# A change to a kernel

A Trainium2 kernel in Tile. Each change is traced through the code before it is run; then its result is given, and at the end why.

## The inputs

From the reference program:

~~~python
D_MODEL = 1024
BATCH = 1
SEQ = 256
DEPTH = 1
HEAD_DIM = 64
FOX_HEADS = 8
DIFF_HEADS = 4
FOX_WIDTH = FOX_HEADS * HEAD_DIM
DIFF_WIDTH = DIFF_HEADS * 2 * HEAD_DIM
MIX_WIDTH = FOX_WIDTH + DIFF_WIDTH
IN_WIDTH = 3 * FOX_WIDTH + FOX_HEADS + 3 * DIFF_WIDTH
D_FF = ((8 * D_MODEL // 3 + 255) // 256) * 256
BLOCK_Q = 128
EPS = 1e-6
PLE_DIM = 256
SGU_CHUNK = 128
SGU_GROUPS = 8
SGU_WIDTH = D_MODEL
SGU_GROUP_DIM = SGU_WIDTH // SGU_GROUPS
ATT_HEADS = 16
ATT_WIDTH = ATT_HEADS * HEAD_DIM
MOBA_BLOCK = 256
MOBA_TOPK = 3
Q_CHUNK = 64
REL_BUCKETS = 32
REL_MAX_DIST = 1024
D_FF_2 = 4 * D_MODEL
SPLITS = (SGU_WIDTH, SGU_WIDTH, ATT_WIDTH, ATT_WIDTH, ATT_WIDTH, D_MODEL, D_MODEL)
IN_COLS = sum(SPLITS)
_gather_blocks = jax.vmap(jax.vmap(lambda blocks, idx: blocks[idx]))
_drawn_inputs = setup_inputs
def setup_inputs(seed=0):
    out = dict(first_inputs(seed))
    for name, value in second_inputs(seed + 1).items():
        if name != "x":
            out[name + "_2"] = value
    return out
def setup_inputs(seed=0):
    import zlib
    import numpy as np
    out = dict(_drawn_inputs(seed))
    spreads = {}
    factors = {'ln1_g': 8.0,
     'ln2_g': 8.0,
     'b_f': 8.0,
     'fox_qk_g': 8.0,
     'diff_qk_g': 8.0,
     'diff_lam': 3.128,
     'diff_norm_g': 25.732,
     'ln_v_g_2': 41.912,
     'ln_v_b_2': 64.0,
     'norm_ple_g_2': 200.0,
     'norm_mix_g_2': 8.0,
     'b_sgu_spatial_2': 8.0,
     'rel_bias_2': 27.093,
     'norm_ffn_g_2': 8.0,
     'p_2': 8.0,
     'w_ple_gate_2': 8.0,
     'w_ple_proj_2': 8.0}
    for name, (base, spread) in spreads.items():
        noise = np.random.default_rng([zlib.crc32(name.encode()), seed]).standard_normal(out[name].shape)
        drawn = base * np.exp(spread * noise) if base else spread * noise
        out[name] = __import__('jax').numpy.asarray(drawn.astype(out[name].dtype))
    for name, factor in factors.items():
        out[name] = (out[name] * factor).astype(out[name].dtype)
    return out
~~~

## The kernel

This version passes the check below. Parts that the changes do not touch are left out, as marked.

~~~python
import math
from contextlib import ExitStack
import numpy as np
import concourse.bass as bass
import concourse.tile as tile
from concourse import mybir
from concourse._compat import with_exitstack
F32 = mybir.dt.float32
F32R = mybir.dt.float32r
I32 = mybir.dt.int32
AF = mybir.ActivationFunctionType
ALU = mybir.AluOpType
AX = mybir.AxisListType
P = 128
D = 1024
KT = 8
NT = 2
FF1 = 2816
NB1 = FF1 // 256
FF2 = 4096
NB2 = FF2 // 512
EPS = 1e-6
NEG = -1e30
LAM_INIT = 0.8 - 0.6 * math.exp(-0.3 * 0)
_PF = {}
# ... lines 26 to 30 left out
PF_W = _n
_PC = {}
# ... lines 33 to 39 left out
PC_W = _n
# ... lines 41 to 47 left out
    m = [(n, u) for n in ("dk", "fv", "dv") for u in range(2)] + [("wo1", h, cb) for h in range(2) for cb in range(2)]
    m.append(("pp",))
    a = ad(0) + ad(1) + ad(2)
    for i, p in reversed(list(enumerate(ORDER))):
        m[p:p] = a[2 * i:2 * i + 2]
    o += m
    def ffn(n, nb, nd):
        gu = lambda b: [("g" + n, b, 0), ("g" + n, b, 1)]
        dn = lambda b: [("d" + n, b, h) for h in range(nd)]
        r = gu(0) + gu(1)
        for b in range(2, nb):
            r += dn(b - 2) + gu(b)
        return r + dn(nb - 2) + dn(nb - 1)
    f = ffn("1", NB1, 1)
    for i, k in enumerate(ad(3)):
        f.insert(12 + 4 * i, k)
    o += f
    for hf in range(2):
        for n in ("v", "q", "k"):
            o += [(n, hf, 0), (n, hf, 1)]
    for n in ("zv", "zu", "ga", "gb"):
        for hf in range(2):
            o += [(n, hf, 0), (n, hf, 1)]
    o += [("wo2", h, cb) for h in range(2) for cb in range(2)]
    o += ffn("2", NB2, 2)
    o += [("pg", hf, h) for hf in range(2) for h in range(2)]
    return o
A1_FIRST, WARM = True, (20, 4, 4, 2)
ON_DVE = ()
ORDER = (3, 6, 6, 8, 9, 11)
PARAMS = ((0.2, 0.8, 2.5, 3, 3, 0.6, 1.5, 1, 0.1, 0.3),
          (0, 0.2, 0.5, 4, 3, 0.3, 1.5, 2, 0, 0.8),
          (0.15, 2, 1, 5, 3, 2, 2, 2, -0.5, 0.3),
          (0.05, 1.0, 2.5, 5, 4, 2, 1.5, 1, 0.05, 0.3),
          (0, 2, 2, 4, 0.5, 0.3, 1, 2, -1.2, 0.3))
SLACK, FILL, LEAD, ROOM, CALM, RAWS, HOT, HALVES, PESLACK, ESLACK = range(10)
SMALL = {1: 8, 2: 6, 4: 16, 8: 4, 32: 4}
class Pace:
    def __init__(self):
        self.t = {}
        self.ready = {}
        self.last = {}
    @staticmethod
    def cells(ap):
        st = ap.ap[0][0]
        o = ap.offset % st if st else ap.offset
        dims = [d for d in ap.ap[1:] if d[1] > 1 and d[0]]
        starts = [o]
        for s, n in dims[:-1]:
            starts = [b + s * i for b in starts for i in range(n)]
        span = dims[-1][0] * (dims[-1][1] - 1) if dims else 0
        name = ap.tensor.name
        return {(name, c) for b in starts for c in range(min(b, b + span) // P, max(b, b + span) // P + 1)}
    def when(self, *aps):
        return max((self.ready.get(c, 0.0) for ap in aps for c in self.cells(ap)), default=0.0)
    def put(self, aps, end):
        for ap in aps:
            for c in self.cells(ap):
                self.ready[c] = end
            self.touch(ap, end)
    def touch(self, ap, end):
        n = ap.tensor.name
        self.last[n] = max(self.last.get(n, 0.0), end)
class Paced:
    def __init__(self, pace, key, engine, cost):
        self.pace, self.key, self.engine, self.cost = pace, key, engine, cost
        pace.t[key] = 0.0
    def __getattr__(self, op):
        f = getattr(self.engine, op)
        def g(*a, **k):
            r = f(*a, **k)
            isap = lambda v: hasattr(v, "tensor") and hasattr(v, "ap")
            outs = [v for v in (k.get("out", a[0] if a else None), k.get("accum_out")) if v is not None]
            ins_ = [v for v in list(a[1:]) + [v for n, v in k.items() if n not in ("out", "accum_out")] if isap(v)]
            ins_ = [v for v in ins_ if isinstance(getattr(v.tensor, "name", None), str)]
            p = self.pace
# ... lines 124 to 131 left out
def _cols(ap):
    n = 1
    for m in ap.shape[1:]:
        n *= m
    return n
def _cost_pe(op, out, ins_, k):
    if op == "transpose":
        return 0.15, 0.107
    lhsT, rhs = k["lhsT"], k["rhs"]
    n = _cols(rhs) / 2400
    if lhsT.dtype == F32:
        n *= 4
        if lhsT.shape[-1] <= 32:
            n /= 4
    return 0.15, max(n, 0.053 if lhsT.shape[-1] <= 64 else 0.107)
def _cost_act(op, out, ins_, k):
    return 0.15, 0.055 + _cols(ins_[0]) / 1200 + (0.22 if k.get("accum_out") is not None else 0.0)
def _cost_dve(op, out, ins_, k):
    return 0.1, 0.07 + max([_cols(out)] + [_cols(v) for v in ins_]) / 960
def _cost_pool(op, out, ins_, k):
    if op == "dma_start":
        return 2.0, 1.1
    return 0.15, 0.5 if k.get("op") == ALU.pow else 0.25
def _cost_dma(op, out, ins_, k):
    return 2.0, _cols(out) * 128 * 4 / 355e3
@with_exitstack
def body(ctx, tc, ins, out):
    nc = tc.nc
    sb = ctx.enter_context(tc.tile_pool(name="sb", bufs=1))
    ps = ctx.enter_context(tc.tile_pool(name="ps", bufs=4, space=bass.MemoryType.PSUM))
    dr = ctx.enter_context(tc.tile_pool(name="dr", bufs=1, space=bass.MemoryType.DRAM))
    E = mybir.EngineType
    ctx.enter_context(tc.manual_schedule(engines={E.PE, E.Activation, E.DVE, E.SP, E.Pool}))
    pace = Pace()
    V = Paced(pace, "DVE", nc.vector, _cost_dve)
    S = Paced(pace, "ACT", nc.scalar, _cost_act)
    G = Paced(pace, "POOL", nc.gpsimd, _cost_pool)
    T = Paced(pace, "PE", nc.tensor, _cost_pe)
    Q = Paced(pace, "DMA", nc.sync, _cost_dma)
    clock = pace.t
    def psA(name):
        return ps.tile([P, 512], F32, tag="A", name=name)
    bfree = []
    st = {"dma": 0, "proc": 0, "part": 0, "used": 0, "hot": 0, "first": None, "phase": 0, "paced": False, "idle": False}
    def psB(name):
        if st["paced"]:
            bfree.sort()
            clock["PE"] = max(clock["PE"], bfree.pop(0))
        return ps.tile([P, 512], F32, tag="B", name=name)
    def free(pt):
        bfree.append(pace.last[pt.tensor.name])
    def slab(name, dt=F32):
        return sb.tile([P, 1024], dt, tag="s", bufs=12, name=name)
    def half(name, dt=F32):
        return sb.tile([P, 512], dt, tag="w", bufs=11, name=name)
    def small(name, w):
        return sb.tile([P, w], F32, tag=f"sm{w}", bufs=SMALL.get(w, 12), name=name)
# ... lines 189 to 202 left out
    NRAW, NSP = 3, 4
    raws, parts, handlers = {}, {}, {}
    live, ring, wfree = [], [], []
    def load_to(n):
        while st["dma"] < min(n, len(order)):
# ... lines 208 to 212 left out
            else:
                raw = sb.tile([P, 2048], F32, tag="raw", bufs=NRAW, name=f"raw{i}")
# ... lines 215 to 220 left out
    def split(wh, wl, raw, a, b):
        if st["paced"] and a == 0:
            wfree.sort()
            clock["ACT"] = max(clock["ACT"], wfree.pop(0))
        S.activation(wh[:, a:b], raw[:, a:b], AF.Copy)
        V.tensor_tensor(wl[:, a:b], raw[:, a:b], wh[:, a:b].bitcast(F32), op=ALU.subtract)
    def process():
# ... lines 228 to 234 left out
        else:
            if c == 0:
                assert len(live) < NSP, (k, live)
                parts[k] = [sb.tile([P, 2048], F32R, tag=q, bufs=NSP, name=f"{q}{i}") for q in ("wh", "wl")]
# ... lines 239 to 252 left out
    def can_process():
        if st["proc"] == len(order):
            return False
        k = order[st["proc"]]
        if k[0] == "ad":
            return on_dve(*k[1:3]) or k[3] == 1 or slot()()
        return k[0] == "a1" or st["part"] or len(live) < NSP
    def use(k, ahead=False, h=1, first=None):
        st["first"] = first
        while place[k] > st["proc"] or (place[k] == st["proc"] and st["part"] <= h):
            process()
        if not ahead:
            st["used"] = max(st["used"], place[k])
        return parts[k]
    def done(k):
        if k in live:
            live.remove(k)
            wfree.append(clock["PE"] + 0.1)
    side = []
    seq = [0]
    def run(gen, rank=1):
        seq[0] += 1
        side.append([rank, seq[0], gen, ()])
        side.sort(key=lambda e: e[:2])
        advance(side[[e[2] for e in side].index(gen)])
    def par(n):
        return PARAMS[st["phase"]][n]
    def on(*aps, slack=None):
        return lambda: pace.when(*aps) <= clock["PE"] + (par(SLACK) if slack is None else slack)
    def onp(*aps):
        return lambda: pace.when(*aps) <= clock["PE"] + par(PESLACK)
    def slot(n=1):
        return lambda: sum(f <= clock["PE"] + par(SLACK) for f in bfree) >= n
    def flag(*names):
        return lambda: all(n in flags for n in names)
    def idle():
        return st["idle"]
# ... lines 290 to 303 left out
    def raw_here():
        r = raws[st["proc"]]
        return pace.when(*(r if isinstance(r, list) else [r[:, :src[st["proc"]][1]]])) <= clock["PE"] + par(RAWS)
    def ahead():
        return sum(k[0] != "ad" for k in order[st["used"] + 1:st["proc"]]) + (0.5 if st["part"] else 0)
    def pe_only():
        return order[st["proc"]][0] == "ad" and not on_dve(*order[st["proc"]][1:3])
    def on_dve(s, q):
        return s == 3 or (s, q) in ON_DVE
# ... lines 313 to 325 left out
    def until(*conds):
        n = 0
        while not all(c() for c in conds):
            st["idle"] = True
            if not tick():
                clock["PE"] += 0.1
            st["idle"] = False
            n += 1
            assert n < 1000, ("stuck", [e[:3] for e in side], flags, bfree, clock)
    flags = set()
    pf = sb.tile([P, PF_W], F32, name="pf")
# ... lines 337 to 340 left out
    for t in range(NT):
        xt = sb.tile([P, D], F32, name=f"x{t}")
# ... lines 343 to 345 left out
    pc = sb.tile([P, PC_W], F32, name="pc")
    bias_t = sb.tile([P, 4096], F32, tag="bias", name="bias1")
    al = bias_t[:, 0:1280].rearrange("p (h k) -> p h k", k=256)
    def pfs(name, i=0, w=None):
        a, b = _PF[name]
        return pf[:, a + i:(b if w is None else a + i + w)]
    def pcs(name):
        a, b = _PC[name]
        return pc[:, a:b]
    ident = pfs("ident")
    ones = sb.tile([P, P], F32, name="ones")
    V.memset(ones, 1.0)
    def mm3(acc, a, b, start, stop):
        (ah, al_), (bh, bl) = a, b
        T.matmul(acc, lhsT=ah, rhs=bh, start=start, stop=False)
        T.matmul(acc, lhsT=al_, rhs=bh, start=False, stop=False)
        T.matmul(acc, lhsT=ah, rhs=bl, start=False, stop=stop)
    mhalf = sb.tile([P, 32], F32, name="mhalf")
    G.memset(mhalf, -0.5)
    def rsqrt(ss, w, inv, name):
        a = small(name + "a", w)
        y = small(name + "y", w)
        G.tensor_scalar(a, ss, inv, EPS, op0=ALU.mult, op1=ALU.add)
        G.tensor_tensor(y, a, mhalf[:, 0:w], op=ALU.pow)
        return y
    def rsqrt_steps(ss, w, inv, y, name):
        a = small(name + "a", w)
        q = small(name + "q", w)
        V.tensor_scalar(a, ss, 0.5 * inv, 0.5 * EPS, op0=ALU.mult, op1=ALU.add)
        yield
        V.tensor_scalar(y.bitcast(I32), a.bitcast(I32), -0.5, float(0xDF3759DF - (1 << 32) - (1 << 22)),
# ... lines 377 to 385 left out
    def zipped(*gens):
        gens = list(gens)
        while gens:
            for g in list(gens):
                try:
                    next(g)
                except StopIteration:
                    gens.remove(g)
    def hT_tiles(name):
        both = sb.tile([P, KT, 512], F32R, tag="hT", name=f"{name}b")
        hi, lo = both[:, :, 0:256], both[:, :, 256:512]
        return [(hi[:, :, t * P:(t + 1) * P], lo[:, :, t * P:(t + 1) * P]) for t in range(NT)], hi, lo, both
    def tr4(src, n, name):
        pt = psB(name)
        for j in range(n):
            T.transpose(pt[:, j * P:(j + 1) * P], src[:, j * P:(j + 1) * P], ident)
        return pt
    def split_act(pt, n, hi, lo, k0, scale=None):
        s = pt[:, :n * P].rearrange("p (k t) -> p k t", t=P)
        h, l = hi[:, k0:k0 + n, :], lo[:, k0:k0 + n, :]
        if scale is None:
            S.activation(h, s, AF.Copy)
            V.tensor_tensor(l, s, h.bitcast(F32), op=ALU.subtract)
        else:
            S.activation(h, s, AF.Copy, scale=scale)
            V.scalar_tensor_tensor(l, s, scale, h.bitcast(F32), op0=ALU.mult, op1=ALU.subtract)
    def sumsq(xt, name):
        ss = small(name + "ss", 1)
        junk = slab(name + "j")
        S.activation(junk, xt, AF.Square, accum_out=ss)
        return ss
    cond = sb.tile([P, 8], F32, name="cond")
    S.activation(cond, pfs("c"), AF.Silu)
    condz = sb.tile([P, KT, 32], F32, name="condz")
    V.memset(condz, 0.0)
    V.tensor_copy(condz[:, :, 0:1], cond.unsqueeze(2))
    bp1 = sb.tile([P, 8], F32, name="bp1")
    V.tensor_scalar(bp1, pfs("bsc"), 1.0, None, op0=ALU.add)
    sc1 = sb.tile([P, KT], F32, name="sc1")
    sh1 = sb.tile([P, KT], F32, name="sh1")
# ... lines 426 to 442 left out
    def keep_warm(n):
        for _ in range(n):
            T.matmul(warm[:, 0:P], lhsT=ones, rhs=ones, start=True, stop=True)
# ... lines 446 to 449 left out
    for t in range(NT):
        ss = sumsq(x[t], f"n1{t}")
        rx.append(rsqrt(ss, 1, 1.0 / D, f"n1{t}"))
        xn1.append(slab(f"xn1{t}"))
    if not A1_FIRST:
        process()
    keep_warm(WARM[1])
    def scale_x(t, a, b):
        V.tensor_scalar(xn1[t][:, a:b], x[t][:, a:b], rx[t], None, op0=ALU.mult)
# ... lines 459 to 476 left out
    def modulate2(j):
        pt = pts1.pop(j)
        full = half(f"full{j}")[:, :256]
        S.activation(hh1[:, j, :], pt[:, :256], AF.Identity, scale=sc1[:, j:j + 1], bias=sh1[:, j:j + 1])
        S.activation(full, pt[:, :256], AF.Identity, scale=sc1[:, j:j + 1], bias=sh1[:, j:j + 1])
        V.tensor_tensor(hl1[:, j, :], full, hh1[:, j, :].bitcast(F32), op=ALU.subtract)
    fgh = sb.tile([P, 64], F32R, name="fgh")
    fgl = sb.tile([P, 64], F32R, name="fgl")
    modulate(0)
    use(("ko", 0), first=lambda: modulate2(0))
    for t in range(NT):
        S.activation(xn1[t][:, P:D], x[t][:, P:D], AF.Copy, scale=rx[t])
    for j in range(KT):
        wh, wl = use(("ko", j))
        for p in range(3):
            for cb in range(3):
                c = slice(cb * 512, cb * 512 + 512)
                for t in range(NT):
                    T.matmul(accs[cb][t], lhsT=hT[t][p // 2][:, j, :], rhs=(wh, wl, wh)[p][:, c],
# ... lines 496 to 513 left out
    def piece(acc, x_, k, u, first, last, a=0):
        for j in range(4):
            wh, wl = use(k, h=j // 2)
            kt = u * 4 + j
            c = slice(j * 512 + a, j * 512 + a + acc.shape[-1])
            mm3(acc, (x_[0][:, kt, :], x_[1][:, kt, :]), (wh[:, c], wl[:, c]), first and j == 0, last and j == 3)
            if j < 3:
                tick()
    def proj(key, dst_fn, nflag=None):
        for t in range(NT):
            acc = psA("".join(map(str, key)) + f"_{t}")
            for u in range(2):
                if nflag:
                    halves(nflag, hT, t, u)
                piece(acc, hT[t], key + (u,), u, u == 0, u == 1)
                if t == NT - 1:
                    done(key + (u,))
                if u == 1:
                    run(dst_fn(t, acc), 0)
                tick()
    def head_sq(u, ss, name):
        sq = half(f"{name}sq")
        S.activation(sq, u, AF.Square)
        V.tensor_reduce(ss, sq.rearrange("p (h d) -> p h d", d=64), axis=AX.X, op=ALU.add)
    def head_scale(u, r):
        u3 = u.rearrange("p (h d) -> p h d", d=64)
        V.tensor_tensor(u3, u3, r.unsqueeze(2).broadcast_to([P, 8, 64]), op=ALU.mult)
    def rev(ap):
        n = ap.shape[-1]
        return bass.AP(ap.tensor, ap.offset + n - 1, [list(ap.ap[0]), [-1, n]])
# ... lines 544 to 579 left out
    def copy_T(pt, name):
        o = half(name + "pT")
        S.activation(o, pt, AF.Copy)
        return o
    HG = (((0, 2, 4, 6), (1, 3, 5, 7)), ((0, 2), (1, 3), (4, 6), (5, 7)))
    groups = [0]
    def calm():
        return max(clock["ACT"], clock["DVE"]) <= clock["PE"] + par(CALM)
    def room():
        return groups[0] < par(ROOM)
    def attention(qT, kT, bias, extra, row, vt, vflag, dst, name):
        state = {}
        def pair(t, n, heads):
            yield slot(2), room, calm
            groups[0] += 2
            nm = f"{name}{t}{n}"
            for q, sp in enumerate(scores(qT, kT, heads, t, extra, nm)):
                run(group(t, sp, heads[q], f"{nm}{q}"))
# ... lines 598 to 627 left out
        def launch():
            for t in range(NT):
                state[t] = {"rs": small(f"{name}{t}rs", 8), "n": len(HG[t])}
                for n in range(0, len(HG[t]), 2):
                    run(pair(t, n, HG[t][n:n + 2]))
        launch()
    fss = sb.tile([P, 32], F32, name="fss")
    dss = sb.tile([P, 32], F32, name="dss")
# ... lines 636 to 639 left out
    def evac_heads(dst, acc):
        S.activation(dst, acc, AF.Copy)
    def sum_heads(u, ss, name):
        sq = half(f"{name}sq")
        S.activation(sq, u, AF.Square)
        return lambda: V.tensor_reduce(ss, sq.rearrange("p (h d) -> p h d", d=64), axis=AX.X, op=ALU.add)
    gains = {}
    for n in ("foxg", "diffg"):
        g = sb.tile([P, 2], F32, name=n)
# ... lines 649 to 651 left out
    R = half("R", F32R)[:, 0:256]
    selr = sb.tile([P, 8], F32R, name="selr")
    cq = sb.tile([P, 16], F32, name="cq")
    vv = [slab(f"vv{t}") for t in range(NT)]
    mixed = [slab(f"mixed{t}") for t in range(NT)]
    def log_forget(z, e, lf):
        s2, sq, acc = (sb.tile([P, 16], F32, name=f"lg{i}") for i in range(3))
        V.tensor_scalar(s2, e, 2.0, None, op0=ALU.add)
# ... lines 660 to 662 left out
        V.tensor_tensor(s2, s2, e, op=ALU.mult)
        yield
        V.tensor_tensor(sq, s2, s2, op=ALU.mult)
# ... lines 666 to 671 left out
        V.scalar_tensor_tensor(acc, acc, 2.0, s2, op0=ALU.add, op1=ALU.mult)
        V.tensor_scalar(z, z, 0.0, None, op0=ALU.min)
# ... lines 674 to 678 left out
    def heads_T(u, r, gname, dst, i, name):
# ... lines 680 to 686 left out
        for t in range(NT):
            yield on(pts[t])
            S.activation(dst[i][:, :, t * P:(t + 1) * P], pts[t].rearrange("p (a t) -> p a t", t=P), AF.Copy,
                         scale=gains[gname][:, i:i + 1])
            free(pts[t])
    def finish(*gens):
        for g in gens:
            for _ in g:
                pass
    lf = half("lf")[:, 0:256].rearrange("p (t h) -> p t h", h=P)
    G.memset(lf, 0.0)
    def fox_prep(pg):
# ... lines 699 to 713 left out
        z, na, e = (sb.tile([P, 16], F32, name=f"ls{i}") for i in range(3))
        yield on(pz[:, 0:16])
        S.activation(z, pz[:, 0:16], AF.Copy)
        free(pz)
        fr = small("fr", 32)
        c1 = rsqrt_steps(fss, 32, 1.0 / 64, fr, "fx")
        for _ in range(4):
            next(c1)
        V.tensor_scalar(na, z, 0.0, 2.0, op0=ALU.min, op1=ALU.mult)
        V.tensor_tensor(na, na, z, op=ALU.subtract)
# ... lines 724 to 731 left out
        for i in range(2):
            yield from heads_T(fu, fr, "foxg", fqkT, i, "fx")
        for t in range(NT):
            sum_heads(du[t][:, 0:512], dss[:, t * 8:t * 8 + 8], f"df{t}")()
# ... lines 736 to 755 left out
    def dk_heads(t, acc):
        yield on(acc)
        evac_heads(du[t][:, 512:1024], acc)
        sum_heads(du[t][:, 512:1024], dss[:, 16 + t * 8:24 + t * 8], f"dk{t}")()
        flags.add(f"dk{t}")
    nlam = sb.tile([P, 1], F32, name="nlam")
    def lam():
        yield
        lamb = small("lamb", 8)
        lv = pcs("lam").rearrange("p (a d) -> p a d", d=64)
        lp = half("lp")[:, 0:128].rearrange("p (a d) -> p a d", d=64)
        V.tensor_tensor(lp[:, 0, :], lv[:, 0, :], lv[:, 1, :], op=ALU.mult)
        V.tensor_tensor(lp[:, 1, :], lv[:, 2, :], lv[:, 3, :], op=ALU.mult)
        V.tensor_reduce(lamb[:, 0:2], lp, axis=AX.X, op=ALU.add)
        S.activation(lamb[:, 2:4], lamb[:, 0:2], AF.Exp)
        V.scalar_tensor_tensor(nlam, lamb[:, 2:3], LAM_INIT, lamb[:, 3:4], op0=ALU.add, op1=ALU.subtract)
        V.tensor_scalar(nlam, nlam, -1.0, None, op0=ALU.mult)
    def diff_qk():
        yield flag("dk0", "dk1", "fox_qk"), on(dss)
        r = small("dr", 32)
        finish(rsqrt_steps(dss, 32, 1.0 / 64, r, "df"))
        dqkT.extend(slab(f"dqkT{i}").rearrange("p (a t) -> p a t", t=256) for i in range(2))
        for i in range(2):
            yield from heads_T(du, r, "diffg", dqkT, i, "df")
        flags.add("diff_qk")
    def fox_row(t):
        c = cq[:, t * 8:t * 8 + 8].rearrange("p (a b) -> p b a", b=2)
        return lambda heads: c[:, heads[0] % 2, heads[0] // 2:heads[0] // 2 + len(heads)]
    def fox_start():
        yield flag("fox_qk", "fox_c")
        attention(fqkT[0], fqkT[1], lambda h, nk: al[:, 4, 256 - nk:256], (selr, R), fox_row,
                             lambda k: vv[k][:, 0:512], "fv1", [m[:, 0:512] for m in mixed], "fa")
    def keep(dst, kflag, scale=None):
        def f(t, acc):
            yield on(acc)
            if scale is None:
                S.activation(dst(t), acc, AF.Copy)
            else:
                S.activation(dst(t), acc, AF.Copy, scale=scale[t])
            flags.add(f"{kflag}{t}")
        return f
    dstate = {}
    def diff_group(t, n, h0, gs):
# ... lines 799 to 810 left out
        yield on(e[1], slack=par(ESLACK))
# ... lines 812 to 814 left out
        for j in range(gs):
            c = slice(j * nk, (j + 1) * nk)
            V.tensor_scalar(e[1][:, c], e[1][:, c], r[1][:, j:j + 1], None, op0=ALU.mult)
            V.scalar_tensor_tensor(e[0][:, c], e[0][:, c], r[0][:, j:j + 1], e[1][:, c], op0=ALU.mult, op1=ALU.add)
# ... lines 819 to 840 left out
        sq = half(f"dsq{t}")
        S.activation(sq, pv, AF.Square)
        ss = small(f"dss{t}", 4)
        V.tensor_reduce(ss, sq.rearrange("p (h d) -> p h d", d=P), axis=AX.X, op=ALU.add)
        r = rsqrt(ss, 4, 1.0 / P, f"dn{t}")
        V.tensor_scalar(r, r, 1.0 - LAM_INIT, None, op0=ALU.mult)
        V.tensor_tensor(mixed[t][:, 512:1024].rearrange("p (h d) -> p h d", d=P), pv.rearrange("p (h d) -> p h d", d=P),
# ... lines 848 to 855 left out
    def diff():
        yield flag("diff_qk")
        for t in range(NT):
            gs = 4 // (t + 1)
            dstate[t] = {"n": 4 // gs}
            for n, h0 in enumerate(range(0, 4, gs)):
                run(diff_group(t, n, h0, gs))
    mT = []
    def fox_out():
        for t in range(NT):
            yield flag("fa0", "fa1"), onp(mixed[t][:, 0:512]), slot()
            mT.append((slab(f"mTh{t}", F32R).rearrange("p (k t) -> p k t", t=P),
                       slab(f"mTl{t}", F32R).rearrange("p (k t) -> p k t", t=P)))
            pt = tr4(mixed[t][:, 0:512], 4, f"mf{t}")
            yield on(pt)
            split_act(pt, 4, mT[t][0], mT[t][1], 0)
            free(pt)
            flags.add(f"mT0{t}")
    rows2, bz, ap2 = {}, {}, {}
    rows2[0] = bias_t[:, 1280:2304]
    sh2 = sb.tile([P, KT], F32, name="sh2")
    sc2 = sb.tile([P, KT], F32, name="sc2")
    def ada2_start(s, q):
        z = half(f"bz{s}{q}")
        G.memset(z, 0.0)
        G.dma_start(z[0:1, :], ins["bada2"][:, s * 1024 + q * 512:s * 1024 + q * 512 + 512])
        return z
    def ada2_finish(s, q, r):
        c = slice(q * 512, q * 512 + 512)
        yield onp(r), slot()
        if s in (1, 2):
            c = slice(q * 4, q * 4 + 4)
            pb = psB(f"pb{s}{q}")
            for i in range(4):
# ... lines 890 to 901 left out
        yield on(pb)
        S.activation(rows2[s][:, c], pb, AF.Copy)
        free(pb)
        flags.add(f"ada{s}{q}")
# ... lines 906 to 936 left out
    def bcast_row(src_, name):
        g = slab(name)
        G.dma_start(g, src_.partition_broadcast(P))
        return g
# ... lines 941 to 944 left out
    for k in range(KT):
        c = slice(k * 8, k * 8 + 8)
        mm3(pg[0:8, 0:256], (fgh[:, c], fgl[:, c]), (hh1[:, k, :], hl1[:, k, :]), k == 0, k == KT - 1)
    run(fox_prep(pg), 0)
# ... lines 949 to 956 left out
    pp = dr.tile([NT, P, D], F32, name="pp")
    pTh = half("pTh", F32R)
    pTl = half("pTl", F32R)
    def ple_prep():
        pT = half("pT")
        G.dma_start(pT, ins["p2T"])
        yield on(pT)
        V.tensor_copy(pTh, pT)
        V.tensor_tensor(pTl, pT, pTh.bitcast(F32), op=ALU.subtract)
        flags.add("pT")
    def ple_proj():
        for t in range(NT):
            o_ = slab(f"ppo{t}")
            for cb in range(2):
# ... lines 971 to 973 left out
                for k in range(2):
                    o = k * 1024 + cb * 512
                    a = slice(k * 256 + t * P, k * 256 + t * P + P)
                    mm3(acc, (pTh[:, a], pTl[:, a]), (wh[:, o:o + 512], wl[:, o:o + 512]), k == 0, k == 1)
                yield on(acc)
                S.activation(o_[:, cb * 512:(cb + 1) * 512], acc, AF.Copy)
                free(acc)
            G.dma_start(pp[t], o_)
# ... lines 982 to 987 left out
                until(on(mTs[t][0][:, h * 4:h * 4 + 4, :], mTs[t][1][:, h * 4:h * 4 + 4, :]))
                for cb in range(2):
                    if h == 0:
                        acc[t, cb] = psA(f"{name}{t}{cb}")
                    piece(acc[t, cb], mTs[t], (name, h, cb), h, h == 0, h == 1)
                    if t == NT - 1:
                        done((name, h, cb))
                    if h == 1:
                        run(fin(t, cb, acc[t, cb]), 0)
                    tick()
    def hot(gen):
        st["hot"] += 1
        yield from gen
        st["hot"] -= 1
    def residual(gate, nxt, scale=None):
        def f(t, cb, acc):
            return hot(g(t, cb, acc))
        def g(t, cb, acc):
            c = slice(cb * 512, cb * 512 + 512)
            if gate is not None:
                yield flag(f"ada{gate}{cb}"), on(acc)
                tmp = half("rg")
                V.tensor_tensor(tmp, acc, rows2[gate][:, c], op=ALU.mult)
                V.tensor_tensor(x[t][:, c], x[t][:, c], tmp, op=ALU.add)
            else:
                yield on(acc)
                if scale is None:
                    V.tensor_tensor(x[t][:, c], x[t][:, c], acc, op=ALU.add)
                else:
                    V.scalar_tensor_tensor(x[t][:, c], acc, scale[t], x[t][:, c], op0=ALU.mult, op1=ALU.add)
            yield from nxt(t, cb)
        return f
    rstd = {}
    def rms(t, cb, name, ssq):
        c = slice(cb * 512, cb * 512 + 512)
        if cb == 0:
            ssq[t] = small(f"{name}ss{t}", 2)
        junk = half(name + "j")
        S.activation(junk, x[t][:, c], AF.Square, accum_out=ssq[t][:, cb:cb + 1])
        if cb == 1:
            a = small(f"{name}a{t}", 1)
            r = sb.tile([P, 1], F32, name=f"{name}r{t}")
            G.tensor_tensor(a, ssq[t][:, 0:1], ssq[t][:, 1:2], op=ALU.add)
            G.tensor_scalar(a, a, 1.0 / D, EPS, op0=ALU.mult, op1=ALU.add)
            G.tensor_tensor(r, a, mhalf[:, 0:1], op=ALU.pow)
            rstd[name, t] = r
    def norm_shift(name, hTn, nflag):
        ssq = {}
        def f(t, cb):
            yield on(x[t][:, cb * 512:cb * 512 + 512])
            rms(t, cb, name, ssq)
            if cb == 0:
                return
            r = rstd[name, t]
            yield on(r, slack=par(ESLACK))
            xn = slab(f"{name}x{t}")
            for g in range(2):
                S.activation(xn[:, g * 512:g * 512 + 512], x[t][:, g * 512:g * 512 + 512], AF.Copy, scale=r)
            for g in range(2):
                yield onp(xn[:, g * 512:g * 512 + 512]), slot()
                pt = tr4(xn[:, g * 512:g * 512 + 512], 4, f"{name}t{t}{g}")
                run(hot(shift_steps(pt, hTn, t, g, f"{nflag}{t}{g}")), 0)
        return f
    def shift_steps(pt, hTn, t, g, name):
        yield on(pt), flag(f"ada1{g}", f"ada2{g}")
        full = half(f"full{t}{g}")
        for j in range(4):
            k = 4 * g + j
            c = slice(j * P, (j + 1) * P)
            if j < 2:
                V.tensor_scalar(full[:, c], pt[:, c], sc2[:, k:k + 1], sh2[:, k:k + 1], op0=ALU.mult, op1=ALU.add)
            else:
                S.activation(full[:, c], pt[:, c], AF.Identity, scale=sc2[:, k:k + 1], bias=sh2[:, k:k + 1])
        free(pt)
        h, l = hTn[t][0][:, 4 * g:4 * g + 4, :], hTn[t][1][:, 4 * g:4 * g + 4, :]
        full3 = full.rearrange("p (k t) -> p k t", t=P)
        yield on(full, slack=par(ESLACK))
        S.activation(h, full3, AF.Copy)
        yield on(h, slack=par(ESLACK))
        V.tensor_tensor(l, full3, h.bitcast(F32), op=ALU.subtract)
        flags.add(name)
    def norm_plain(name, hTn, gain, nflag, after=None):
        ssq = {}
        def f(t, cb):
            yield onp(x[t][:, cb * 512:cb * 512 + 512]), slot()
            pt = tr4(x[t][:, cb * 512:cb * 512 + 512], 4, f"{name}t{t}{cb}")
            rms(t, cb, name, ssq)
            if cb == 1 and after is not None:
                after(t, rstd[name, t])
            yield on(pt)
            hi, lo = hTn[t]
            for k in range(4 * cb, 4 * cb + 4):
                S.activation(hi[:, k, :], pt[:, k % 4 * P:k % 4 * P + P], AF.Copy, scale=gain[:, k:k + 1])
            yield on(hi[:, 4 * cb, :], slack=par(ESLACK))
            for k in range(4 * cb, 4 * cb + 4):
                V.scalar_tensor_tensor(lo[:, k, :], pt[:, k % 4 * P:k % 4 * P + P], gain[:, k:k + 1],
                                       hi[:, k, :].bitcast(F32), op0=ALU.mult, op1=ALU.subtract)
            free(pt)
            flags.add(f"{nflag}{t}{cb}")
        return f
    def halves(nflag, hTn, t, u):
        until(flag(f"{nflag}{t}{u}"), on(hTn[t][0][:, 4 * u:4 * u + 4, :], hTn[t][1][:, 4 * u:4 * u + 4, :]))
    def spare():
        return st["idle"] and "wo1" in flags
# ... lines 1092 to 1096 left out
    def feature_piece(acc, k, f):
        for k0 in range(0, KT, 2):
            wh, wl = use(k + (k0 // 4,), h=k0 % 4 // 2)
            cs = [slice((kt % 4) * 512 + f * P, (kt % 4) * 512 + f * P + P) for kt in (k0, k0 + 1)]
            for i, c in enumerate(cs):
                T.matmul(acc, lhsT=wh[:, c], rhs=hT_all[2][:, k0 + i, :], start=k0 + i == 0, stop=False)
            for i, c in enumerate(cs):
                T.matmul(acc[:, 0:256], lhsT=wl[:, c], rhs=hT_all[0][:, k0 + i, :], start=False, stop=k0 + i == KT - 1)
            if k0 < KT - 2:
                tick()
    def ffn(n, nb, nk, act, act_end, act_t, fin, nflag):
        acc = {}
        aT = {}
        def tiles(b, p):
            if (b, p) not in aT:
                aT[b, p] = [half(f"aT{q}{n}{b}{p}", F32R).rearrange("p (k t) -> p k t", t=256) for q in "hl"]
            return aT[b, p]
        def up_first(t):
            until(slot())
            pu = psB(f"up{n}0{t}")
            for u in range(2):
                halves(nflag, hT, t, u)
                piece(pu, hT[t], ("g" + n, 0, u), u, u == 0, u == 1)
                if t == NT - 1:
                    done(("g" + n, 0, u))
                if u == 1:
                    run(mid_first(t, pu), 0)
                tick()
        def mid_first(t, pu):
# ... lines 1126 to 1130 left out
            yield on(pt[:, :nk * P])
            c = slice(t * P, (t + 1) * P)
            for p in range(nk // 2):
                hi, lo = tiles(0, p)
                src_ = pt[:, p * 256:p * 256 + 256].rearrange("p (k t) -> p k t", t=P)
                S.activation(hi[:, :, c], src_, AF.Copy)
                V.tensor_tensor(lo[:, :, c], src_, hi[:, :, c].bitcast(F32), op=ALU.subtract)
                flags.add(f"aT{n}0{p}{t}")
            free(pt)
        def up(b):
            for q in range(2):
                st_ = {"n": 0} if q == 0 or nk == 4 else st_
                for f in range(2):
                    until(slot())
                    pu = psB(f"up{n}{b}{q}{f}")
                    feature_piece(pu, ("g" + n, b), 2 * q + f)
                    if q and f:
                        for u in range(2):
                            done(("g" + n, b, u))
                    run(mid(b, q if nk == 4 else 0, q, f, pu, st_), 0)
                    tick()
        def mid(b, p, q, f, pu, st_):
# ... lines 1153 to 1160 left out
            yield on(a, slack=par(ESLACK))
            S.activation(hi, a, AF.Copy)
            yield on(hi, slack=par(ESLACK))
            V.tensor_tensor(lo, a, hi.bitcast(F32), op=ALU.subtract)
# ... lines 1165 to 1201 left out
    def silu_t(pu):
        sg = half("sg")
        S.activation(sg[:, 0:256], pu[:, 0:256], AF.Silu)
        yield on(sg[:, 0:256], slack=par(ESLACK))
        V.tensor_tensor(sg[:, 0:256], sg[:, 0:256], pu[:, 256:512], op=ALU.mult)
        return sg
    def halves_sum(out_, pu):
        S.activation(out_, pu[:, 256:512], AF.Copy)
        yield on(out_, slack=par(ESLACK))
        V.tensor_tensor(out_, pu[:, 0:256], out_, op=ALU.add)
    def feat(q, f, pu, st_):
        k = ("g", "u")[q] if st_.get("two") else "g"
        if k not in st_:
            st_[k] = half("fs")
        yield from halves_sum(st_[k][:, f * 256:f * 256 + 256], pu)
    def silu_f(q, f, pu, st_):
        st_["two"] = True
        yield from feat(q, f, pu, st_)
    def silu_end(st_):
        sg, u = st_["g"], st_["u"]
        yield on(sg, slack=par(ESLACK))
        S.activation(sg, sg, AF.Silu)
        yield on(sg, u, slack=par(ESLACK))
        V.tensor_tensor(sg, sg, u, op=ALU.mult)
        return sg
    def relu2_f(q, f, pu, st_):
        yield from feat(q, f, pu, st_)
    def relu2_end(st_):
        r = st_["g"]
        yield on(r, slack=par(ESLACK))
        V.scalar_tensor_tensor(r, r, 0.0, r, op0=ALU.max, op1=ALU.mult)
        return r
    def relu2(pu):
        r = half("rl")
        S.activation(r, pu, AF.Relu)
        yield on(r, slack=par(ESLACK))
        V.tensor_tensor(r, r, r, op=ALU.mult)
        return r
    def rel_bias():
# ... lines 1241 to 1254 left out
        rd = dr.tile([16, 384], F32, name="rd")
        G.dma_start(rd, rt[0:16, 0:384])
        h = sb.tile([P, 4096], F32, tag="bias", name="bias2").rearrange("p (h k) -> p h k", k=256)
# ... lines 1258 to 1262 left out
    def lazy(name):
        if name not in late:
            late[name] = hT_tiles(name)
        return late[name][0]
    class Lazy:
        def __init__(self, name):
            self.name = name
        def __getitem__(self, t):
            return lazy(self.name)[t]
    rs4sq = {}
    def after4(t, r):
        q = sb.tile([P, 1], F32, name=f"rs4sq{t}")
        G.tensor_tensor(q, r, r, op=ALU.mult)
        rs4sq[t] = q
# ... lines 1277 to 1284 left out
        def __init__(self, d, *k):
            self.d, self.k = d, k
        def __getitem__(self, t):
            return self.d[self.k + (t,)] if self.k else self.d[t]
# ... lines 1289 to 1292 left out
    def rms_rows():
        yield flag("n301"), slot()
        pr = psB("prr")
        for t in range(NT):
            yield flag(f"n3{t}1"), on(rstd["n3", 0])
            yield onp(rstd["n3", t])
            T.matmul(pr[:, t * P:(t + 1) * P], lhsT=rstd["n3", t].broadcast_to([P, P]), rhs=ident, start=True, stop=True)
        yield on(pr[:, 0:256])
        S.activation(rrow[:, 0:256], pr[:, 0:256], AF.Copy, scale=0.125)
        S.activation(rrow[:, 256:512], pr[:, 0:256], AF.Copy)
        free(pr)
        flags.add("rrow")
    run(rms_rows())
    def take_T(acc, dst, f, i, tflag):
        yield on(acc)
        d = dst[:, f, :]
        yield from halves_sum(d, acc)
        yield flag("rrow"), on(d, rrow, slack=par(ESLACK))
        V.tensor_tensor(d, d, rrow[:, i * 256:i * 256 + 256], op=ALU.mult)
        flags.add(f"{tflag}{f}")
    def proj_T(key, dst, i, tflag):
        for f in range(4):
            acc = psA("".join(map(str, key)) + f"T{f}")
            feature_piece(acc, key, f)
            if f == 3:
                for u in range(2):
                    done(key + (u,))
            run(take_T(acc, dst, f, i, tflag), 0)
            tick()
# ... lines 1322 to 1326 left out
        def moba(hf=hf, qk=qk):
            yield flag(*(f"m{c}{hf}{f}" for c in "qk" for f in range(4))), on(qk[0], qk[1])
            attention(qk[0], qk[1], lambda h, nk: rev(hbs[0][:, hf * 8 + h, 0:nk]), None, None,
                                 lambda k: vm[k][:, hf * 512:(hf + 1) * 512], f"mv{hf}1",
                                 [y[:, hf * 512:(hf + 1) * 512] for y in yb], f"ma{hf}")
# ... lines 1332 to 1338 left out
    def gelu_to(dst, hf, nxt=None):
        def f(t, acc):
            yield on(acc)
            S.activation(dst[t][:, hf * 512:hf * 512 + 512], acc, AF.Gelu_apprx_tanh, scale=rs3[t])
            if nxt is not None:
                yield from nxt(t)
        return f
    def ln_v(t):
        yield on(gv[t])
        s_ = sb.tile([P, 2, 6], F32, tag="bnst", bufs=2, name=f"st{t}")
        for g in range(2):
            V.bn_stats(s_[:, g, :], gv[t][:, g * 512:(g + 1) * 512])
        mv = small(f"mv{t}", 2)
        V.bn_aggr(mv, s_)
        r = rsqrt(mv[:, 1:2], 1, 1.0, f"lnv{t}")
        yield on(r, slack=par(ESLACK))
        V.tensor_scalar(gv[t], gv[t], mv[:, 0:1], r, op0=ALU.subtract, op1=ALU.mult)
        yield
        V.tensor_tensor(gv[t], gv[t], lgB, op=ALU.mult)
        yield
        V.tensor_tensor(gv[t], gv[t], lbB, op=ALU.add)
# ... lines 1360 to 1363 left out
    def mix(t):
        for g0 in range(0, 8, 4):
# ... lines 1366 to 1371 left out
            for g in range(g0, g0 + 4):
                c = slice(g * P, (g + 1) * P)
                V.scalar_tensor_tensor(ya[t][:, c], pm[:, (g - g0) * P:(g - g0 + 1) * P], pfs("bs", g, 1), ya[t][:, c],
                                       op0=ALU.add, op1=ALU.mult)
# ... lines 1376 to 1379 left out
    def gate(dst, hf, gflag, nxt=None):
        def f(t, acc):
            yield on(acc)
            sg = half("sgm")
            S.activation(sg, acc, AF.Sigmoid, scale=rs3[t])
            yield flag(f"{gflag}{t}"), on(sg)
            c = slice(hf * 512, hf * 512 + 512)
            V.tensor_tensor(dst[t][:, c], dst[t][:, c], sg, op=ALU.mult)
            flags.add(f"g{gflag}{hf}{t}")
            if nxt is not None:
                yield from nxt(t, hf)
        return f
# ... lines 1392 to 1394 left out
    def merge(t, hf):
        yield flag(f"gya{hf}{t}")
        c = slice(hf * 512, hf * 512 + 512)
        V.tensor_tensor(yb[t][:, c], yb[t][:, c], ya[t][:, c], op=ALU.add)
        if not mT2:
            for q in range(NT):
                mT2.append((slab(f"m2h{q}", F32R).rearrange("p (k t) -> p k t", t=P),
                            slab(f"m2l{q}", F32R).rearrange("p (k t) -> p k t", t=P)))
        yield onp(yb[t][:, c]), slot()
        pt = tr4(yb[t][:, c], 4, "mt2")
        yield on(pt)
        split_act(pt, 4, mT2[t][0], mT2[t][1], 4 * hf)
        free(pt)
        flags.add(f"mU{hf}{t}")
    for hf in range(2):
        proj(("gb", hf), gate(yb, hf, f"ma{hf}", merge))
    st["phase"] = 3
    until(lambda: len(mT2) == 2)
    out_proj("wo2", mT2, "mU", residual(None, norm_plain("n4", Lazy("n4"), pcs("nffn"), "n4", after4)))
    hT = lazy("n4")
    hT_all = late["n4"][1:]
    st["phase"] = 4
    nfinB = bcast_row(ins["nfin"], "nfinB")
    ffn("2", NB2, 4, relu2_f, relu2_end, relu2, residual(None, norm_plain("n5", Lazy("n5"), pcs("nple"), "n5"), rs4sq), "n4")
    hT = lazy("n5")
    ppt = [slab(f"ppt{t}") for t in range(NT)]
    for t in range(NT):
        G.dma_start(ppt[t], pp[t])
    xg = [slab(f"xg{t}") for t in range(NT)]
    ms = {}
    def last(t, a, b, acc):
        yield on(acc)
        c = slice(a, b)
        sg = half("sgp")[:, 0:b - a]
        S.activation(sg, acc, AF.Sigmoid, scale=rstd["n5", t])
        yield on(sg, slack=par(ESLACK))
        V.tensor_tensor(sg, sg, ppt[t][:, c], op=ALU.mult)
        V.tensor_tensor(x[t][:, c], x[t][:, c], sg, op=ALU.add)
        yield on(x[t][:, c], slack=par(ESLACK))
        q = small(f"fs{t}{a}", 1)
        junk = half("fj")[:, 0:b - a]
        S.activation(junk, x[t][:, c], AF.Square, accum_out=q)
        V.tensor_tensor(xg[t][:, c], x[t][:, c], nfinB[:, c], op=ALU.mult)
        m = small(f"ms{t}{a}", 1)
        G.tensor_scalar(m, q, 1.0 / D, EPS if a == 0 else ms[t], op0=ALU.mult, op1=ALU.add)
        ms[t] = m
        if b < D:
            return
        r = small(f"fr{t}", 1)
        G.tensor_tensor(r, m, mhalf[:, 0:1], op=ALU.pow)
        yield on(r, slack=par(ESLACK))
        o = slab(f"o{t}")
        V.tensor_scalar(o[:, 0:512], xg[t][:, 0:512], r, None, op0=ALU.mult)
        S.activation(o[:, 512:1024], xg[t][:, 512:1024], AF.Copy, scale=r)
        for g in range(2):
            c = slice(g * 512, g * 512 + 512)
            Q.dma_start(out[t * P:(t + 1) * P, c], o[:, c])
    for t in range(NT):
        for cb in range(2):
            n = 2 if t and cb else 1
            w = 512 // n
            for i in range(n):
                acc = psA(f"pga{t}{cb}{i}")[:, 0:w]
                for u in range(2):
                    halves("n5", hT, t, u)
                    piece(acc, hT[t], ("pg", cb, u), u, u == 0, u == 1, a=i * w)
                    if t and i == n - 1:
                        done(("pg", cb, u))
                    if u == 1:
                        run(last(t, cb * 512 + i * w, cb * 512 + (i + 1) * w, acc), 0)
                    tick()
    until(lambda: not side)
def _unit(w):
    k = w.shape[0] // P
    return w.reshape(k, P, w.shape[1]).transpose(1, 0, 2).reshape(P, -1)
def _col(v):
    return v.reshape(-1, P).T
def _bucket(n):
    n = np.maximum(n, 0)
    nf = np.maximum(n, 16).astype(np.float32)
    large = 16 + (np.log(nf / np.float32(16)) / np.float32(math.log(1024 / 16)) * np.float32(16)).astype(np.int32)
    return np.where(n < 16, n, np.minimum(large, 31))
def _layout(i):
    f = np.float32
    i = {k: np.asarray(v) for k, v in i.items()}
    A = {}
    rep = lambda v: np.broadcast_to(v.reshape(1, -1), (P, v.size))
    A["x"] = i["x"].reshape(256, D)
    w_ada, b_ada = i["w_ada"][0], i["b_ada"][0]
    w_in = i["w_in"][0]
    fq, fk, fv, fg, dq, dk, dv = np.split(w_in, np.cumsum([512, 512, 512, 8, 512, 512]), axis=1)
    pf = np.zeros((P, PF_W), f)
    def put(name, a):
        s, e = _PF[name]
        pf[:, s:e] = a
    put("c", _col(i["c"][0]))
    put("ln1", _col(i["ln1_g"][0]))
    put("foxg", np.tile(i["fox_qk_g"][0].T, (2, 1)))
    put("diffg", np.tile(i["diff_qk_g"][0].T, (2, 1)))
# ... lines 1494 to 1501 left out
    def putc(name, a):
        s, e = _PC[name]
        pc[:, s:e] = a
# ... lines 1505 to 1551 left out
    U, K = [], []
    def add(key, w):
        K.append(key)
        U.append(_unit(w))
    def cols(key, w):
        for h in range(2):
            add(key + (h,), w[h * 512:(h + 1) * 512])
    def outp(key, w):
        for h in range(2):
            for cb in range(2):
                add((key, h, cb), w[h * 512:(h + 1) * 512, cb * 512:(cb + 1) * 512])
# ... lines 1563 to 1568 left out
    for b in range(NB1):
        c = slice(b * 256, (b + 1) * 256)
        cols(("g1", b), np.concatenate([wg[:, c], wu[:, c]], 1))
        add(("d1", b, 0), wd[c])
# ... lines 1573 to 1586 left out
    U = [U[at[k]] for k in _order() if k in at]
# ... lines 1588 to 1594 left out
def kernel(**inputs):
# ... lines 1596 to 1598 left out
    A = _layout(inputs)
    arrays, ins = {}, {}
    for name, a in A.items():
        arrays[f"in_{name}_dram"] = a
        ins[name] = nc.dram_tensor(f"in_{name}_dram", a.shape, mybir.dt.from_np(a.dtype), kind="ExternalInput").ap()
    out = nc.dram_tensor("out_0_dram", (256, D), F32, kind="ExternalOutput").ap()
# ... lines 1605 to 1609 left out
~~~

## The check

Each version is built for the chip and then run in the instruction-level simulator with its race detector on. The run must end, and the outputs must be finite and agree with the reference within bounds. A version can fail by a data race, a semaphore race, a deadlock, NaN or inf, wrong values, a read of memory that it has not written, or a refusal by the build. The simulator fills memory that was never written with NaN and refuses most reads of bytes that still belong to an earlier tile. Tile gives a tile its slot at its first write; tiles of one tag take their slots in the order in which the code first writes them, while other ready work may be reordered; a deadlock over slots is found when the kernel is built.

## Change 1, to the kernel above

~~~diff
--- before.py
+++ after.py
@@ -81,7 +81,7 @@
           (0.05, 1.0, 2.5, 5, 4, 2, 1.5, 1, 0.05, 0.3),
           (0, 2, 2, 4, 0.5, 0.3, 1, 2, -1.2, 0.3))
 SLACK, FILL, LEAD, ROOM, CALM, RAWS, HOT, HALVES, PESLACK, ESLACK = range(10)
-SMALL = {1: 8, 2: 6, 4: 16, 8: 4, 32: 4}
+SMALL = {1: 8, 2: 6, 3: 4, 4: 16, 8: 4, 32: 4}
 class Pace:
     def __init__(self):
         self.t = {}
@@ -1021,15 +1021,14 @@
     def rms(t, cb, name, ssq):
         c = slice(cb * 512, cb * 512 + 512)
         if cb == 0:
-            ssq[t] = small(f"{name}ss{t}", 2)
+            ssq[t] = small(f"{name}ss{t}", 3)
         junk = half(name + "j")
-        S.activation(junk, x[t][:, c], AF.Square, accum_out=ssq[t][:, cb:cb + 1])
-        if cb == 1:
-            a = small(f"{name}a{t}", 1)
+        S.activation(junk, x[t][:, c], AF.Square, scale=D ** -0.5, accum_out=ssq[t][:, cb:cb + 1])
+        if cb == 0:
+            G.tensor_scalar(ssq[t][:, 2:3], ssq[t][:, 0:1], EPS, None, op0=ALU.add)
+        else:
             r = sb.tile([P, 1], F32, name=f"{name}r{t}")
-            G.tensor_tensor(a, ssq[t][:, 0:1], ssq[t][:, 1:2], op=ALU.add)
-            G.tensor_scalar(a, a, 1.0 / D, EPS, op0=ALU.mult, op1=ALU.add)
-            G.tensor_tensor(r, a, mhalf[:, 0:1], op=ALU.pow)
+            G.tensor_scalar(r, ssq[t][:, 1:2], ssq[t][:, 2:3], -0.5, op0=ALU.add, op1=ALU.pow)
             rstd[name, t] = r
     def norm_shift(name, hTn, nflag):
         ssq = {}
@@ -1433,21 +1432,20 @@
         yield on(x[t][:, c], slack=par(ESLACK))
         q = small(f"fs{t}{a}", 1)
         junk = half("fj")[:, 0:b - a]
-        S.activation(junk, x[t][:, c], AF.Square, accum_out=q)
+        S.activation(junk, x[t][:, c], AF.Square, scale=D ** -0.5, accum_out=q)
         V.tensor_tensor(xg[t][:, c], x[t][:, c], nfinB[:, c], op=ALU.mult)
         m = small(f"ms{t}{a}", 1)
-        G.tensor_scalar(m, q, 1.0 / D, EPS if a == 0 else ms[t], op0=ALU.mult, op1=ALU.add)
+        G.tensor_scalar(m, q, EPS if a == 0 else ms[t], -0.5 if b == D else None, op0=ALU.add,
+                        **(dict(op1=ALU.pow) if b == D else {}))
         ms[t] = m
         if b < D:
             return
-        r = small(f"fr{t}", 1)
-        G.tensor_tensor(r, m, mhalf[:, 0:1], op=ALU.pow)
+        r = m
         yield on(r, slack=par(ESLACK))
         o = slab(f"o{t}")
-        V.tensor_scalar(o[:, 0:512], xg[t][:, 0:512], r, None, op0=ALU.mult)
-        S.activation(o[:, 512:1024], xg[t][:, 512:1024], AF.Copy, scale=r)
-        for g in range(2):
-            c = slice(g * 512, g * 512 + 512)
+        S.activation(o[:, 640:1024], xg[t][:, 640:1024], AF.Copy, scale=r)
+        V.tensor_scalar(o[:, 0:640], xg[t][:, 0:640], r, None, op0=ALU.mult)
+        for c in (slice(640, 1024), slice(0, 640)):
             Q.dma_start(out[t * P:(t + 1) * P, c], o[:, c])
     for t in range(NT):
         for cb in range(2):
~~~

### Trace

1. The hunks in order.
 - `SMALL` gains `3: 4`: a new pool tag `sm3` with four slots of [P, 3] fp32.
 - `rms`: `ssq[t]` goes from width 2 (tag `sm2`) to width 3 (tag `sm3`). Square gets `scale=D ** -0.5`. A Pool add writes column 2 at cb 0. At cb 1 one Pool `tensor_scalar` with add and pow replaces three Pool instructions, and the tile `a` (tag `sm1`) goes.
 - `last`, sums: Square gets the same scale; `m` is `q + EPS` or `q + ms[t]`, and at `b == D` also a pow of -0.5.
 - `last`, tail: `fr{t}` (tag `sm1`) goes and `r = m`. The output split moves from 512/512 to 640/384, with ACT first, and the two stores use the new slices.

2. Values in `rms`. Square computes func(scale * in), so with scale 1024 ** -0.5 = 1/32 each element becomes x²/1024, and 1/32 is an exact power of two. Column 0 holds the sum over the first 512 columns divided by D, column 1 the same for the second half. Column 2 = column 0 + EPS. Then r = (column 1 + column 2) ** -0.5. The old form was ((s0 + s1)/D + EPS) ** -0.5. These are equal up to rounding.

3. Who writes column 2 before the read? `f(t, cb)` in `norm_shift` and `norm_plain` calls `rms(t, cb, ...)`. Is cb 0 certain to come first? `out_proj` runs `for cb in range(2)` in `h == 1` and starts `fin(t, cb, acc)` per cb with rising sequence numbers. Even the old code needed cb 0 first, since `if cb == 0: ssq[t] = small(...)` creates the dictionary entry; a reverse order would raise KeyError in both. In `residual`, a generator for cb 1 could overtake only if cb 0's wait were later; the entry creation binds both versions equally, but timing changes could alter it. In `norm_plain`, cb 0 waits `slot()` and `onp(x[t][:, 0:512])`; cb 1 waits the same kind on its own half. `advance` is left out, with `side` sorted by rank and sequence. The conditions for cb 0 concern data issued earlier, so cb 0 is ready no later in the visible lines. Column 2 is written at cb 0 by Pool, and read at cb 1 by Pool.

4. Pool to Pool ordering. The skill's GPSIMD page says consecutive Pool instructions are no barrier between Q7 cores, but core k serves partitions 16k to 16k+15 of each. The cb 1 instruction reads column 2 on its own partitions, as a per-partition scalar. Tile tracks the read-after-write on tile `ssq[t]` and generates its semaphores itself. Is `manual_schedule` a removal of that? The passing code's `G.tensor_tensor(a, ...)` followed by `G.tensor_scalar(a, a, ...)` relies on the same tracking with no hand-written wait. Nothing here has raw semaphores.

5. Operand legality: `G.tensor_scalar(r, ssq[:,1:2], ssq[:,2:3], -0.5, op0=add, op1=pow)` mixes a pointer scalar [P, 1] fp32 and an immediate. The kernel's `G.tensor_scalar(m, q, 1.0 / D, ... ms[t], op0=mult, op1=add)` already puts an immediate first and a [P, 1] AP second on Pool. The reverse mix, AP first and immediate second, differs only in place; `V.tensor_scalar(gv[t], gv[t], mv[:, 0:1], r, ...)` takes an AP first. All operands are SBUF, so Pool reaches them. ALU.pow on Pool is already used in `tensor_tensor` there. Is pow as the second op of a `tensor_scalar` accepted on Pool? The Trainium skill does not say, and no printed line refuses it; `_cost_pool` keys on `op` only and so charges 0.25 rather than 0.5, which moves only the schedule model.

6. `G.tensor_scalar(ssq[t][:, 2:3], ssq[t][:, 0:1], EPS, None, op0=ALU.add)` has the form of `V.tensor_scalar(bp1, pfs("bsc"), 1.0, None, op0=ALU.add)`. Input and output are different columns. ACT's accumulator writes column 0 before; the Square of cb 1 writes column 1, disjoint from column 2. Could ACT at cb 1 clash with Pool's column 2 write? Byte ranges 4:8 and 8:12 are disjoint.

7. `Pace.cells` works on blocks of P = 128 columns by tile name, so columns 0 to 2 share a cell. Pool's put at cb 0 sets the time of the tile; the next ACT write and Pool read update it. `rstd` tile `r` has its own name, and `on(r, ...)` reads the cell set by the pow. `Paced.__getattr__` is partly left out; `ins_` takes `a[1:]`, which includes the scalar AP `ssq[:, 2:3]`, and drops None and floats through `isap`. Closed.

8. Slots of tag `sm3`. Users: norms n3, n4, n5 and the first norm of ffn 1, each with two t. `rms` is reached from `norm_shift` and `norm_plain`; the printed names are a `norm_shift` before ffn 1, n3, n4 and n5. That is at most eight allocations over four slots. Allocation five (n4, t 0 if n3 is second) needs the first norm's tile released. Its last reader is the pow at that norm's cb 1, which was traced long before, and which depends on nothing in the later norm. Within one norm two tiles are live, so four slots hold two norms. No cycle.
 Tag `sm2` loses these tiles and keeps `mv{t}`; `sm1` loses `a` and `fr`. Fewer users of a tag only lengthens the time before reuse.

9. Space: `sm3` adds four small slots per partition. The pool text pads SBUF to 32×128B in a form which is about partitions; the growth is 48 bytes, or 128 bytes at 32 each. The full total cannot be formed from the printed lines.

10. `last`, sums. Pieces: t 0: (0,512), (512,1024); t 1: (0,512), (512,768), (768,1024), since n = 2 if t and cb. For t 1: m0 = q0 + EPS; m512 = q512 + m0, no pow, scalar2 None; m768 = (q768 + m512) ** -0.5. `EPS if a == 0 else ms[t]` is op0's scalar, `-0.5 if b == D else None` scalar2, and `dict(op1=ALU.pow)` only at D. With b < D `op1` is omitted, as in `op0=ALU.add` calls with None elsewhere. q is already divided by D through the scale. The sum equals mean square + EPS, as before.

11. Does `r = m` lose anything? `ms[t] = m` at b == D is not read again for that t. m for t 1 depends on ms[1], separate from ms[0]. The tile `m` in `sm1` (eight slots) is read by V and S afterwards. Allocations of `sm1` in `last`: q and m for five pieces, ten, against eight slots. Order: q, m for t 0 a 0; q, m for t 0 a 512; then t 1: six more. The ninth, q768, takes slot 1 (q of t 0 a 0), whose reader is Pool's m; the tenth, m768, takes m of t 0 a 0, whose reader is m of t 0 a 512. Both readers are earlier. The old code had two more. `junk` and `xg` are unchanged.

12. The tail: ACT writes o[:, 640:1024], DVE writes o[:, 0:640]; together 1024 columns, no gap. Both read `xg[t]`, whose columns (0:512 and 512:1024 for t 0; 0:512, 512:768 and 768:1024 for t 1) were written by DVE `tensor_tensor`, one piece each. At b == D every piece of that t has been traced, provided pieces ran in order; ms[t] needs that also. DVE's 0:640 reads columns written by two DVE pieces, and Tile tracks both. The output DMA slices (640,1024) and (0,640) match what each engine wrote; `o` is a fresh slab. `c` is rebound only after its last use, and each store's DRAM region is disjoint: together they cover the row.

13. Square with a float scale and `accum_out`: S.activation with `scale=0.125` exists with Copy, and Square with accum_out exists. The ScalarE page gives scale as an input and the accumulator as an output of one ACTIVATE. The accumulator takes the function's results, so the scale enters before Square, as step 2 used. `last` writes `junk` from x, finite and scaled down.

14. Weighing. The riskiest new access is the cb 1 Pool read of `ssq[t][:, 2:3]`, closed by `G.tensor_scalar(ssq[t][:, 2:3], ssq[t][:, 0:1], EPS, None, op0=ALU.add)` in the cb 0 call, on the same tile that Tile tracks. The remaining doubt is pow as op1 of Pool's `tensor_scalar` with a pointer first scalar. No fault follows from the printed lines, so the forecast is a pass, with a build refusal as the next possibility.

Verdict before the run: it passes the check (chance of passing: 86 in 100).

### Result

The version was refused by the build.

~~~text
AssertionError: tensor_scalar on nc.gpsimd: op0=add and op1=pow must each be one of bypass, add, subtract, mult, max, min, is_equal, is_gt, is_ge, is_le, is_lt, the Pool engine's TENSOR_SCALAR op set (neuron-cc: NCC_IXCG966 "Instruction engine check failed (Pool)"; a bit-vector op pair is a Vector-engine-only form there, NCC_IBIR766). not_equal and the bit-vector ops run on nc.vector.tensor_scalar; divide, pow, mod and abs_max on neither engine's tensor_scalar
  line 1018, in g: yield from nxt(t, cb)
  line 1037, in f: rms(t, cb, name, ssq)
  line 1031, in rms: G.tensor_scalar(r, ssq[t][:, 1:2], ssq[t][:, 2:3], -0.5, op0=ALU.add, op1=ALU.pow)
  line 118, in g: r = f(*a, **k)
~~~

## Trying a fix

The message refuses `tensor_scalar` on `nc.gpsimd` with op0=add and op1=pow: pow is missing from the Pool set it lists, and it names neither engine's `tensor_scalar` for pow. Its lines 1018, 1037, 1031 and 118 run from `residual` through the norm's `f` and `rms` to the `Paced` wrapper. The change set this off by folding sum and power into one instruction; the passing kernel took the power with `tensor_tensor` and `mhalf`. Step 5 of the trace raised the doubt but dismissed it. `last` repeats the slip at `b == D` through `dict(op1=ALU.pow)`, which this build had not reached. The repair must supply the exponent as a tensor, so each power becomes a Pool `tensor_tensor` with `mhalf[:, 0:1]`. The sum goes in place into column 2, and `m` is raised in place, so neither `a` nor `fr` returns.

~~~diff
--- before.py
+++ after.py
@@ -1029,5 +1029,6 @@
         else:
             r = sb.tile([P, 1], F32, name=f"{name}r{t}")
-            G.tensor_scalar(r, ssq[t][:, 1:2], ssq[t][:, 2:3], -0.5, op0=ALU.add, op1=ALU.pow)
+            G.tensor_tensor(ssq[t][:, 2:3], ssq[t][:, 1:2], ssq[t][:, 2:3], op=ALU.add)
+            G.tensor_tensor(r, ssq[t][:, 2:3], mhalf[:, 0:1], op=ALU.pow)
             rstd[name, t] = r
     def norm_shift(name, hTn, nflag):
@@ -1436,10 +1437,10 @@
         V.tensor_tensor(xg[t][:, c], x[t][:, c], nfinB[:, c], op=ALU.mult)
         m = small(f"ms{t}{a}", 1)
-        G.tensor_scalar(m, q, EPS if a == 0 else ms[t], -0.5 if b == D else None, op0=ALU.add,
-                        **(dict(op1=ALU.pow) if b == D else {}))
+        G.tensor_scalar(m, q, EPS if a == 0 else ms[t], None, op0=ALU.add)
         ms[t] = m
         if b < D:
             return
         r = m
+        G.tensor_tensor(r, m, mhalf[:, 0:1], op=ALU.pow)
         yield on(r, slack=par(ESLACK))
         o = slab(f"o{t}")
~~~

Both powers now use the `tensor_tensor` form that the passing kernel builds, and the remaining Pool `tensor_scalar` calls use only add in the touched lines. The in-place operands match exactly, and `ms[t]` is not read again after the last piece. No tile is added. The risks left are the single-op form with a None scalar on Pool, the space of tag `sm3`, whose total rests on left-out lines, and a changed order of the paced schedule. These look small. Chance of passing: 88 in 100.

The patched version was refused by the build.

~~~text
ValueError: Not enough space for pool "sb" with 207.9375 kb per partition, max_allocated=0 in MemoryType.SB. There was 207.8740234375 kb per partition left
  Pool allocated at kernel.py:160
  line 1605, in kernel: body(tc, ins, out)
~~~

### A second try, on top of the first

The run shows the first cause to have held: no refusal of pow is left, and a second fault now shows. Pool `sb` asks for 207.9375 kb per partition where 207.8740234375 kb are left, 65 bytes too much. The change's `3: 4` in `SMALL` added tag `sm3`, four slots of 12 bytes, padded likely to 32 bytes each: 128 bytes, or 0.125 kb. Without them the pool asks for 207.8125 kb, which fits. Step 9 formed that 128 but no total. The first patch added no tile. The repair must supply the running sum without a new tag. After its add, column 0 has no other reader, so EPS and then column 1 are added to it in place. `ssq[t]` returns to width 2 and tag `sm2`, whose six slots the passing kernel already held for these tiles. Lengthening `sm4`'s cycle would free the bytes too, but crowd other users.

~~~diff
--- before.py
+++ after.py
@@ -82,5 +82,5 @@
           (0, 2, 2, 4, 0.5, 0.3, 1, 2, -1.2, 0.3))
 SLACK, FILL, LEAD, ROOM, CALM, RAWS, HOT, HALVES, PESLACK, ESLACK = range(10)
-SMALL = {1: 8, 2: 6, 3: 4, 4: 16, 8: 4, 32: 4}
+SMALL = {1: 8, 2: 6, 4: 16, 8: 4, 32: 4}
 class Pace:
     def __init__(self):
@@ -1022,13 +1022,13 @@
         c = slice(cb * 512, cb * 512 + 512)
         if cb == 0:
-            ssq[t] = small(f"{name}ss{t}", 3)
+            ssq[t] = small(f"{name}ss{t}", 2)
         junk = half(name + "j")
         S.activation(junk, x[t][:, c], AF.Square, scale=D ** -0.5, accum_out=ssq[t][:, cb:cb + 1])
         if cb == 0:
-            G.tensor_scalar(ssq[t][:, 2:3], ssq[t][:, 0:1], EPS, None, op0=ALU.add)
+            G.tensor_scalar(ssq[t][:, 0:1], ssq[t][:, 0:1], EPS, None, op0=ALU.add)
         else:
             r = sb.tile([P, 1], F32, name=f"{name}r{t}")
-            G.tensor_tensor(ssq[t][:, 2:3], ssq[t][:, 1:2], ssq[t][:, 2:3], op=ALU.add)
-            G.tensor_tensor(r, ssq[t][:, 2:3], mhalf[:, 0:1], op=ALU.pow)
+            G.tensor_tensor(ssq[t][:, 0:1], ssq[t][:, 1:2], ssq[t][:, 0:1], op=ALU.add)
+            G.tensor_tensor(r, ssq[t][:, 0:1], mhalf[:, 0:1], op=ALU.pow)
             rstd[name, t] = r
     def norm_shift(name, hTn, nflag):
~~~

The pool returns to 207.8125 kb, below the limit by about 63 bytes, as the change adds no other tile or tag. Column 0 is written by ScalarE, then twice by Pool in program order, and Tile tracks each step; ScalarE's second accumulator output touches column 1 only. Tag `sm2` has the same allocations as in the passing kernel. The remaining risk is a pacing order that the build, which has now traced the whole body, did not refuse. Chance of passing: 93 in 100.

The patched version passed the check.

The run confirms the two columns and the power by `tensor_tensor`; it was not on a chip. The patch cures both faults. It gives up the fused add and pow and column 2, but keeps the scaled Square, `r = m` and the 640/384 split. "Lengthening `sm4`'s cycle would free the bytes" is wrong: more slots in `sm4` would take bytes, and only fewer slots there would free some. The 32 bytes a slot, and so the total of 207.8125 kb, are inferred; no message prints them. "Dismissed" overstates step 5, whose doubt step 14 kept. Neither hunk of the last patch was tested alone.

## Why change 1 failed

The rule that decides the refusal comes from the message: an op belongs to the set of one instruction on one engine, and add is in the set of Pool's `tensor_scalar` while pow is not. In the printed lines the passing kernel was protected because it takes `ALU.pow` only in `G.tensor_tensor`, with the exponent read from the tile that `G.memset(mhalf, -0.5)` fills.

The runs showed a second fault, hidden behind the first. A tag reserves all its slots in the pool, whatever number of tiles is live, and the pool has to fit in the space left in a partition. The passing kernel had less than one more four-slot tag to spare. Its sums lived in tag `sm2`, which the pool held already. Taking pow out of `tensor_scalar` was therefore not enough: the return from three columns to two in `ssq` was needed as well, or some other saving of at least the 65 missing bytes.

On a chip. The build refuses this version, so no program exists and nothing reaches a chip.

The trace in hindsight. Step 5 went wrong. It asked the deciding question, "Is pow as the second op of a `tensor_scalar` accepted on Pool?", and answered it with "no printed line refuses it", after citing pow's use in `tensor_tensor`. The printed code hinted otherwise: `mhalf` is a whole tile that carries the constant -0.5 into `tensor_tensor`, although a `tensor_scalar` takes constants as immediates, as the `G.tensor_scalar` directly before it in `rsqrt` does. That points to pow being unavailable there, without proving it.

Step 10 walked the pow in `last` and checked its arithmetic and the form of its arguments, but not whether the instruction takes the op. Step 14 kept the doubt but ranked it below a pass.

Step 9 stopped too early. It had the right growth and said rightly that the printed lines give no total, but step 14 then left space out of the weighing. An unknown total is a risk for any new tag, and here a column that nobody else read made the tag unnecessary. The patched version uses that column and passed.

The slot reuse that steps 8 and 11 check plays no part in either refusal.

To carry over. When a change folds an op into another instruction as `op1`, check that this instruction on this engine takes the op; its use in `tensor_tensor` does not show that `tensor_scalar` takes it, and a constant tile such as `mhalf` is a sign that it may not. When a change adds a pool tag and the total cannot be formed, count its slots as an open risk and look for a tile already held that can serve.
